# A change to a kernel

A Trainium2 kernel in raw Bass. Each change is traced through the code before it is run; then its result is given, and at the end why.

## The inputs

From the reference program:

~~~python
D_MODEL = 1024
BATCH = 1
SEQ = 1024
DEPTH = 1
D_MIX = D_MODEL
D_SGU = D_MIX // 2
SGU_GROUPS = 4
SGU_GROUP_DIM = D_SGU // SGU_GROUPS
CHUNK = 128
N_HEADS = 8
HEAD_DIM = (D_MIX - D_SGU) // N_HEADS
N_KV_HEADS = 2
GQA_GROUP = N_HEADS // N_KV_HEADS
ROT_DIM = HEAD_DIM // 4
ROPE_THETA = 500000.0
IDX_HEADS = 8
IDX_DIM = 64
TOPK_MAX = 256
Q_BLOCK = 128
D_FF = 4 * D_MODEL
EPS = 1e-6
COL_SIZES = (D_SGU, D_SGU,
             N_HEADS * HEAD_DIM,
             N_KV_HEADS * HEAD_DIM,
             N_KV_HEADS * HEAD_DIM,
             IDX_HEADS * IDX_DIM,
             IDX_DIM,
             IDX_HEADS)
D_IN = sum(COL_SIZES)
_first_inputs = first_inputs
_narrow_inputs = first_inputs
RWKV_WIDTH = D_MODEL // 2
RWKV_HEAD = 64
RWKV_HEADS = RWKV_WIDTH // RWKV_HEAD
DECAY_LORA = 64
AAA_LORA = 64
GATE_LORA = 128
LNX_EPS = 64e-5
DECAY_SCALE = math.exp(-0.5)
SSM_WIDTH = D_MODEL // 2
SSM_GROUP = 16
SSM_GROUPS = SSM_WIDTH // SSM_GROUP
SSM_STATE = 64
def setup_inputs(seed=0):
    out = dict(first_inputs(seed))
    for name, value in second_inputs(seed + 1).items():
        if name != "x":
            out[name + "_2"] = value
    return out
def setup_inputs(seed=0):
    import zlib
    import numpy as np
    out = dict(_drawn_inputs(seed))
    spreads = {}
    factors = {}
    for name, (base, spread) in spreads.items():
        noise = np.random.default_rng([zlib.crc32(name.encode()), seed]).standard_normal(out[name].shape)
        drawn = base * np.exp(spread * noise) if base else spread * noise
        out[name] = __import__('jax').numpy.asarray(drawn.astype(out[name].dtype))
    for name, factor in factors.items():
        out[name] = (out[name] * factor).astype(out[name].dtype)
    return out
~~~

## The kernel

This version passes the check below. Parts that the changes do not touch are left out, as marked.

~~~python
from contextlib import ExitStack
import numpy as np
import concourse.bass as bass
from concourse import mybir
P = 128
S = 1024
D = 1024
HALF = 512
KT = D // P
NT = S // P
D_SGU = 512
HEADS = 8
# ... lines 13 to 61 left out
        self.sem = nc.alloc_semaphore(name) if ctx is None else ctx.enter_context(nc.semaphore(name))
# ... lines 63 to 66 left out
    def __init__(self, of, base, every=1):
        self.sem, self.of, self.base, self.every = of.sem, of, base, every
    def at(self, count):
        return self.of.n + self.base + self.every * count
class Core:
# ... lines 72 to 76 left out
        self.ring = self.sbuf(ctx, "weight_ring", [P, RING, KT * P])
# ... lines 78 to 116 left out
    def shared_flag(self, name):
        if name not in self.shared:
            self.shared[name] = Signal(self.nc, self.ctx, name)
        return self.shared[name]
# ... lines 121 to 140 left out
        self.eng, self.of, self.n = eng, of, of.n
# ... lines 142 to 145 left out
    def wait(self, n=None):
# ... lines 147 to 151 left out
    sem, value = chain
# ... lines 153 to 159 left out
    dve.tensor_tensor(out=low[:, k, :], in0=x[:, k, :], in1=high[:, k, :].bitcast(F32), op=ALU.subtract) \
        .then_inc(K.tile_split.sem, 1)
def prefetch(sp, K, after, used0, total):
    if after is None:
        return
    weights, cols = after
    for last in range(total - RING, total):
        slot = last % RING
        sp.wait_ge(K.slab_used.sem, used0 + RING + last + 1)
        sp.dma_start(K.ring[:, slot, 0:cols], weights[slot]).then_inc(K.slab_loaded[slot].sem, 16)
def rms_norm(nc, K, ctx, src, tiles, out, gain, bias=None, add=None, size=None, eps="eps",
             side=None, store=None):
    size = size or tiles * P
    with ExitStack() as ctx:
        sq = K.sbuf(ctx, "squares", [P, 2, S])
        odd = K.sbuf(ctx, "odd_squares", [P, S])
        root = K.sbuf(ctx, "root", [P, S])
        pairs = tiles // 2
# ... lines 178 to 184 stand in the diff
                    if side:
                        sp.dma_start(side[0], side[1]).then_inc(K.load_done.sem, 16)
                        K.load_done.n += 16
                        sp.wait_ge(K.load_done.sem, K.load_done.n)
                    if store is not None:
                        for t in range(tiles):
                            sp.wait_ge(K.scaled.sem, scaled0 + t + 1)
                            sp.dma_start(store[:, t, :], out[:, t, :]).then_inc(K.store_done.sem, 16)
                        K.store_done.n += 16 * tiles
                        sp.wait_ge(K.store_done.sem, K.store_done.n)
            @block.scalar
            def _(act):
                for p in range(pairs):
                    if p >= 2:
                        act.wait_ge(K.sq_used.sem, used0 + p - 1)
                    act.activation(sq[:, p % 2, :], src[:, 2 * p, :], ACT.Square).then_inc(K.sq_ready.sem, 1)
                act.wait_ge(K.sq_used.sem, used0 + pairs)
                act.activation(root[:], K.psum[:, 4:6, :], ACT.Ln, scale=1.0 / size, bias=K.col(eps)) \
# ... lines 203 to 232 left out
                    to = src if add is not None else out
                    dve.scalar_tensor_tensor(out=to[:, t, :], in0=src[:, t, :], scalar=gain(t), in1=root[:],
                                             op0=ALU.mult, op1=ALU.mult).then_inc(K.scaled.sem, 1)
                    if add is not None and t % 2 == 0:
                        dve.wait_ge(K.scaled.sem, scaled0 + t + 1)
                        dve.tensor_tensor(out=out[:, t, :], in0=src[:, t, :], in1=add[:, t, :], op=ALU.add)
            if add is not None:
                @block.gpsimd
                def _(pool):
                    for t in range(1, tiles, 2):
                        pool.wait_ge(K.scaled.sem, scaled0 + t + 1)
                        pool.tensor_tensor(out=out[:, t, :], in0=src[:, t, :], in1=add[:, t, :], op=ALU.add)
    K.sq_ready.n += pairs
    K.odd_ready.n += pairs
    K.pair_summed.n += pairs
    K.sq_used.n += pairs
    K.root_ready.n += 1
    K.scale_ready.n += 1
# ... lines 251 to 257 stand in the diff
                sp.dma_start(to, of).then_inc(K.load_done.sem, 16)
                K.load_done.n += 16
            sp.wait_ge(K.load_done.sem, K.load_done.n)
TWO_PI_1 = 6.28125
TWO_PI_2 = float(np.float32(np.frombuffer(np.array(
    [np.frombuffer(np.float32(2 * np.pi - 6.28125).tobytes(), np.uint32)[0] & 0xFFFFF000],
    np.uint32).tobytes(), np.float32)[0]))
TWO_PI_3 = float(2 * np.pi - 6.28125 - TWO_PI_2)
MAGIC = 12582912.0
PI_IN = 3.1415925
def reduce_angle(dve, c, out, turns, angle, shift):
    c(dve.tensor_scalar(turns, angle, float(1 / (2 * np.pi)), shift, op0=ALU.mult, op1=ALU.add))
    c(dve.tensor_scalar(turns, turns, MAGIC, None, op0=ALU.add))
    c(dve.tensor_scalar(turns, turns, -MAGIC, None, op0=ALU.add))
    c(dve.scalar_tensor_tensor(out=out, in0=turns, scalar=-TWO_PI_1, in1=angle, op0=ALU.mult, op1=ALU.add))
    c(dve.scalar_tensor_tensor(out=out, in0=turns, scalar=-TWO_PI_2, in1=out, op0=ALU.mult, op1=ALU.add))
    c(dve.scalar_tensor_tensor(out=out, in0=turns, scalar=-TWO_PI_3, in1=out, op0=ALU.mult, op1=ALU.add))
    if shift:
        c(dve.tensor_scalar(out, out, float(shift * 2 * np.pi), None, op0=ALU.add))
    c(dve.tensor_scalar(out, out, PI_IN, -PI_IN, op0=ALU.min, op1=ALU.max))
def opening(nc, K, x, of, cos, sin, room, w_val):
# ... lines 279 to 281 left out
    with ExitStack() as ctx:
# ... lines 283 to 287 left out
        other_sign, step_of_row = (K.sbuf(ctx, name, [P, 1]) for name in ("sign_of_partner", "signed_step_of_row"))
        rows_again = turns[0:16, 0:P]
        rows_ready, step_ready = (K.flag(n).sem for n in ("rows_again_ready", "step_of_row_ready"))
        landed = [K.shared_flag(f"landed_{n}") for n in range(4)]
        landed0 = [f.n for f in landed]
        row_kept, w_val_landed = K.shared_flag("mod_row_kept"), K.shared_flag("w_val_landed")
        slab_added = K.shared_flag("mod_slab_added")
        used0, loaded0, load0 = K.slab_used.n + RING, [f.n for f in K.slab_loaded], K.load_done.n
        sq0, sq_used0, root0, dve0, act0, pe0 = (f.n for f in (K.sq_ready, K.sq_used, K.root_ready, K.dve_done,
                                                               K.act_done, K.pe_done))
        _, after = K.turn_of_ring()
        by_pe = [s for s in range(FIRST_BY_PE, LATER) if (s - FIRST_BY_PE) % 2 == 0 or s > FIRST_BY_PE + 2 * (ALTERNATE - 1)]
        by_dve = [s for s in range(LATER) if s not in by_pe]
        at = {}
        def wait_emptied(eng, s):
            if s in by_pe:
                eng.wait_ge(K.slab_used.sem, used0 + by_pe.index(s) + 1)
            else:
# ... lines 306 to 312 stand in the diff
                sp.dma_start(K.consts[:], K.dram["consts"]).then_inc(K.setup.sem, 16)
                sp.dma_start(pos_i[:], K.dram["positions"].broadcast_to([P, S])).then_inc(K.load_done.sem, 16)
                for half in range(2):
                    tiles = slice(4 * half, 4 * half + 4)
                    sp.dma_start(x[:, tiles, :], of[:, tiles, :]).then_inc(landed[half].sem, 16)
                for s in range(LATER):
                    if s >= RING:
                        wait_emptied(sp, s - RING)
                    sp.dma_start(K.ring[:, s % RING, :], K.dram["w_ada"][s]).then_inc(K.slab_loaded[s % RING].sem, 16)
                sp.dma_start(w_val, K.dram["w_val"]).then_inc(w_val_landed.sem, 16)
                weights, cols = after
                for slot in range(RING):
                    wait_emptied(sp, LATER - RING + slot)
                    sp.dma_start(K.ring[:, slot, 0:cols], weights[slot]).then_inc(K.slab_loaded[slot].sem, 16)
            @block.tensor
            def _(pe):
                def add_to_row(standing, moving, first, last):
                    for h in range(2):
# ... lines 331 to 455 left out
SCORED = [7, 6, 5, 4, 3, 2]
# ... lines 457 to 473 left out
def rotate_and_score(nc, K, x, parts, rot, cos, sin, packed, partner, score, val, w_idx, w_val, bits):
# ... lines 475 to 479 left out
    ahead, after = K.turn_of_ring()
    assert ahead
    steps = [(b, h) for b in SCORED for h in range(HEADS)]
    wide = HEADS * len([b for b in SCORED if b >= 4])
    pairs_by_tile = [sum(n for (t, _), n in PAIRS_BEFORE.items() if t == tile) for tile in range(N)]
    assert 2 * sum(pairs_by_tile) == len(steps)
    with ExitStack() as ctx:
# ... lines 487 to 491 left out
        landed = [K.shared_flag(f"landed_{n}") for n in range(4)]
        landed0 = [f.n for f in landed]
        mod_added, values_made, values_copied = K.shared_flag("mod_added"), K.pe_done, K.dve_done
        high0, split0, tile0, xhigh0, kept0 = K.slab_high.n, K.slab_split.n, K.tile_split.n, K.tile_high.n, K.acc_free.n + 2
        (rows_packed, swapped, times_sin, times_cos, rotated, scores_ready, relu_done, score_added, causal_done) = (
            K.flag(n).sem for n in ("rot_rows_packed", "rot_swapped", "rot_times_sin", "rot_times_cos", "rotated",
                                    "scores_ready", "relu_done", "score_added", "causal_done"))
        unpacked = K.shared_flag("rot_unpacked")
        unpacked0 = unpacked.n
        def two(bank):
            return psum[:, bank:bank + 2, :].rearrange("p b f -> p (b f)")
        def wait_used(eng, t):
            eng.wait_ge(K.slab_used.sem, used0 + t + 1)
        def wait_unpacked(eng, tiles):
            eng.wait_ge(unpacked.sem, unpacked0 + 32 * tiles)
        def first_bank(i):
            return 4 + 2 * (i % 2) if i < wide else 4 + i % 4
        def dots(i):
            n = (steps[i][0] + 1) * P
            return two(first_bank(i))[:, 0:n] if i < wide else psum[:, first_bank(i), 0:n]
# ... lines 512 to 518 stand in the diff
                    sp.wait_ge(K.slab_split.sem, split0 + t - RING + 1)
                    sp.dma_start(K.ring[:, t % RING, :], weights[t]).then_inc(K.slab_loaded[t % RING].sem, 16)
                def load_mod(q):
                    if q < FIRST_BY_RING:
                        if q >= 4:
                            sp.wait_ge(mod_added.sem, mod_added.n + q - 3)
                        sp.dma_start(slots[q % 4], K.dram["w_ada"][2 * KT + q]).then_inc(landed[q % 4].sem, 16)
                        return
                    slot = 2 + (q - FIRST_BY_RING) % 2
                    if q < FIRST_BY_RING + 2:
                        sp.wait_ge(K.slab_split.sem, split0 + RING + slot + 1)
                    else:
                        sp.wait_ge(mod_added.sem, mod_added.n + q - 1)
                    sp.dma_start(K.ring[:, slot, :], K.dram["w_ada"][2 * KT + q]).then_inc(K.slab_loaded[slot].sem, 16)
                for q in range(4):
                    load_mod(q)
                load(RING)
                asked = 4
                for t in range(N):
# ... lines 538 to 547 left out
            def _(pe):
# ... lines 549 to 562 left out
                pe.wait_ge(K.shared_flag("w_val_landed").sem, K.shared_flag("w_val_landed").n)
# ... lines 564 to 620 left out
            def _(pool):
# ... lines 622 to 633 left out
                            at = 2 * TURN * n + h * TURN
                            pool.dma_start(rot[h * HD:h * HD + TURN, t, :], packed[at:at + TURN, :]).then_inc(unpacked.sem, 16)
                def mask_own(b, fill, wait_for):
                    if wait_for:
                        pool.wait_ge(score_added, wait_for)
                    own = score[:, score_at(b) + b * P:score_at(b + 1)]
                    pool.affine_select(out=own, in_=own, pattern=[[-1, P]], compare_op=ALU.is_ge, fill=fill,
                                       base=0, channel_multiplier=1).then_inc(causal_done, 1)
                for bit in range(31):
                    pool.memset(bits[:, 0, bit:bit + 1], (2 << bit) - 1)
                    pool.memset(bits[:, 1, bit:bit + 1], 1 << bit)
                for g, tiles in enumerate(GROUPS):
                    for t in tiles:
                        pack(t)
                    unpack(g)
                pool.memset(score[:, 0:score_at(2)], 0.0).then_inc(causal_done, 1)
                pool.wait_ge(causal_done, 1)
                for b in (0, 1):
# ... lines 652 to 657 stand in the diff
                    dve.wait_ge(K.slab_high.sem, high0 + t + 1)
                    dve.tensor_tensor(out=w_low[:, t % 2, :], in0=K.ring[:, t % RING, :],
                                      in1=w_high[:, t % 2, :].bitcast(F32), op=ALU.subtract).then_inc(K.slab_split.sem, 1)
                def rotate(g):
                    tiles = GROUPS[g]
                    rows, other = slice(0, 2 * TURN * len(tiles)), partner
                    dve.wait_ge(rows_packed, 32 * (tiles[-1] + 1))
                    dve.stream_shuffle(other[rows], packed[rows, :], PARTNER).then_inc(swapped, 1)
                    dve.wait_ge(swapped, g + 1)
                    dve.tensor_tensor(out=packed[rows, :], in0=packed[rows, :], in1=cos[rows, :], op=ALU.mult).then_inc(times_cos, 1)
                    dve.tensor_tensor(out=other[rows], in0=other[rows], in1=sin[rows, :], op=ALU.mult).then_inc(times_sin, 1)
                    dve.wait_ge(times_cos, g + 1)
                    dve.wait_ge(times_sin, g + 1)
                    dve.tensor_tensor(out=packed[rows, :], in0=packed[rows, :], in1=other[rows], op=ALU.subtract).then_inc(rotated, 1)
                def copy_values(n):
                    dve.wait_ge(values_made.sem, values_made.n + n + 1)
                    dve.tensor_copy(val[:, n, :], psum[:, 4 + n % 4, 0:P])
                    dve.tensor_scalar(w_idx[:, n, :], psum[:, 4 + n % 4, P:P + HEADS], HEADS ** -0.5, None,
# ... lines 676 to 741 left out
def select_and_gate(nc, K, parts, merged, score, bits, rot, found, cos, sin, packed):
    high, low = parts
    zu = merged[:, 0:4, :]
    TILES = len(SCORED)
# ... lines 746 to 748 left out
    LEFT = (SCORED[NARROW] + 1) * P >> (FOLDS - 1)
    ours, theirs = slice(SIGNED, TILES), slice(0, SIGNED)
    slabs = 2 * RING
    ahead, after = K.turn_of_ring()
    assert ahead
    with ExitStack() as ctx:
# ... lines 755 to 768 left out
        step = ints("step_bits", [P, 31, TILES])
        w = K.sbuf(ctx, "w_spatial", [P, 4, P])
        bias = K.sbuf(ctx, "b_spatial", [P, 4, P])
        ms = K.sbuf(ctx, "mean_squares", [P, NT, 4])
        marks = K.sbuf(ctx, "marks", [P, (SCORED[NARROW] + 1) * P])[:]
        partner = K.sbuf(ctx, "rot_partners", [P, S])
        mixed = [rot[:, 2 + m // 2, m % 2 * HALF:(m % 2 + 1) * HALF] for m in range(4)] * 2
        mixed[6:8] = [merged[:, 4, m * HALF:(m + 1) * HALF] for m in range(2)]
        gated_squares = [rot[:, o, :] for o in GATED_SQUARES]
        gated_squared = K.sq_ready
        scrap = mixed[0]
        used0, loaded0, load0 = K.slab_used.n, [f.n for f in K.slab_loaded], K.load_done.n
        pool0, pe0 = K.pool_done.n, K.pe_done.n
        mod_made = K.shared_flag("mod_added")
        (slab_rounded, slab_split, token_ready, token_gelued, gate_gelued, squared, mean_made, power_set, inverted, normed, mask_made,
         mix_ready, mix_biased, test_made, signs_counted, narrow_folded, rows_packed, rotated) = (K.flag(n).sem for n in (
             "gate_slab_rounded", "gate_slab_split", "token_ready", "token_gelued", "gate_gelued", "gate_squared", "gate_mean",
             "minus_half_set", "gate_inverted", "gate_normed", "gate_mask_made", "mix_ready", "mix_biased", "test_made",
             "signs_counted", "narrow_folded", "last_rot_rows_packed", "last_rows_rotated"))
# ... lines 788 to 794 stand in the diff
                sp.dma_start(bias[:], K.dram["b_spatial"].broadcast_to([P, 4, P])).then_inc(K.load_done.sem, 16)
                for n, t in enumerate(LAST_ROTATED):
                    for h in range(2):
                        at, of = (2 * n + h) * TURN, h * HD
                        sp.dma_start(packed[at:at + TURN, :], rot[of:of + TURN, t, :]).then_inc(rows_packed, 16)
                        for u in range(2):
                            sp.dma_start(partner[at + 8 * u:at + 8 * u + 8, :], rot[of + 8 - 8 * u:of + 16 - 8 * u, t, :]) \
                                .then_inc(rows_packed, 16)
                for s in range(RING, slabs):
                    sp.wait_ge(K.slab_used.sem, used0 + s + 1)
                    sp.dma_start(K.ring[:, s % RING, :], K.dram["w_u"][s - RING]) \
                        .then_inc(K.slab_loaded[s % RING].sem, 16)
                prefetch(sp, K, after, used0, slabs)
                sp.wait_ge(rotated, 3)
                for n, t in enumerate(LAST_ROTATED):
                    for h in range(2):
                        at = (2 * n + h) * TURN
                        sp.dma_start(rot[h * HD:h * HD + TURN, t, :], packed[at:at + TURN, :]).then_inc(unpacked.sem, 16)
            @block.tensor
            def _(pe):
                def tokens(n, k, first, last):
                    slot, cols, at = k // 2, slice(k % 2 * D_SGU, (k % 2 + 1) * D_SGU), slice(n * P, (n + 1) * P)
# ... lines 817 to 895 left out
            def _(act):
# ... lines 897 to 922 left out
                def count_signs(i):
                    act.wait_ge(test_made, i + 1)
                    for j in range(SIGNED):
                        b = SCORED[j]
# ... lines 927 to 951 left out
            def _(pool):
                def fold_narrow(i):
                    b, before = SCORED[NARROW], FOLDS * folded.index(i)
# ... lines 955 to 1030 left out
            def _(dve):
# ... lines 1032 to 1043 left out
                def keys(j):
                    b = SCORED[j]
                    return score[:, score_at(b):score_at(b + 1)]
                def count_above(j, limit, op=ALU.is_ge):
                    if counted[j % 2]:
                        c.wait(counted[j % 2])
                    counted[j % 2] = c.step(dve.tensor_scalar(
                        above[:, j % 2, 0:(SCORED[j] + 1) * P], keys(j), limit, None, op0=op, op1=ALU.add,
# ... lines 1052 to 1091 left out
                for j in range(SIGNED):
                    limit = (SCORED[j] + 1) * P - 2 * TOPK + 1.0
# ... lines 1094 to 1149 left out
def attend(nc, K, rot, val, never, found, out, gated):
    LOGITS, TURNED, VALUES = 4, 2, 0
    COPIES, SUMS = 4, 4
    order = [1] + SCORED + [0]
# ... lines 1154 to 1168 left out
    with ExitStack() as ctx:
# ... lines 1170 to 1202 left out
            return (turned[:, (i // HEADS) % 2, k:k + width, u % 2, u // 2, :],
                    psum[:, TURNED + n % 2, 0:width * P].rearrange("p (k t) -> p k t", t=P))
        def copies_of(i, who):
            if not 0 <= i < len(steps):
                return []
            return [n for n in range(bank_of[(i, 0)], last_bank[i] + 1) if copier(n) == who]
        def logit_banks(i):
            if i < HEADS:
                return [LOGITS + 2 * (i % 2)]
            if steps[i][0] < 4:
                return [LOGITS + i % 4]
            return [LOGITS + 2 * (i % 2), LOGITS + 2 * (i % 2) + 1]
        bank_user, masked_first = {}, []
        for i in range(len(steps)):
            masked_first.append(max([bank_user.get(bank, -1) + 1 for bank in logit_banks(i)]))
            bank_user.update((bank, i) for bank in logit_banks(i))
        def wait_turned(eng, n):
            i = banks[n][0]
# ... lines 1221 to 1227 stand in the diff
                    half = gated[:, 3, h * HALF:(h + 1) * HALF]
                    pool.tensor_tensor(out=half, in0=out[:, 0, h * HALF:(h + 1) * HALF], in1=half, op=ALU.mult) \
                        .then_inc(K.pool_done.sem, 1)
                pool.memset(power[:], -0.5).then_inc(power_set, 1)
                for t in range(4):
                    if t == 3:
                        pool.wait_ge(gated_squared.sem, gated_squared.n + 1)
                    pool.tensor_scalar(gated[:, t, :], gated[:, t, :], K.col("g_out_sgu", t), None, op0=ALU.mult) \
                        .then_inc(gain_taken, 1)
                pool.wait_ge(gated_rooted.sem, gated_rooted.n + 2)
                for t in range(4):
                    pool.wait_ge(gain_taken, t + 1)
                    pool.tensor_tensor(out=gated[:, t, :], in0=gated[:, t, :], in1=gated_root, op=ALU.mult) \
                        .then_inc(gated_normed.sem, 1)
                pool.wait_ge(power_set, 1)
                for a in range(NT):
                    m = ms[:, a % 2:a % 2 + 1]
                    pool.wait_ge(mean_made, a + 1)
                    pool.tensor_tensor(out=m, in0=m, in1=power[:], op=ALU.pow).then_inc(inverted, 1)
            @block.tensor
            def _(pe):
# ... lines 1249 to 1309 left out
                for name in ("rot_unpacked", "rot_last_unpacked"):
                    pe.wait_ge(K.shared_flag(name).sem, K.shared_flag(name).n)
# ... lines 1312 to 1376 left out
            def _(dve):
# ... lines 1378 to 1380 left out
                def select(j, part):
                    s, n = never[:, score_at(SCORED[j]):score_at(SCORED[j] + 1)], (SCORED[j] + 1) * P
# ... lines 1383 to 1397 left out
                def mask(i):
                    b, u = steps[i]
                    a, n = i // HEADS, (b + 1) * P
                    if u == 0 and b in SCORED:
# ... lines 1402 to 1435 left out
                for i in range(len(steps) + 10):
# ... lines 1437 to 1444 left out
                    if i // HEADS < len(SCORED):
# ... lines 1446 to 1457 left out
def mix_and_ffn(nc, K, x_twin, room_twin, hid_twin, weights, x_from, w_up, w_down, gain, bias, first, x_dram, kept, out=None):
# ... lines 1459 to 1461 left out
    ahead, after = K.turn_of_ring()
# ... lines 1463 to 1484 left out
    order = []
# ... lines 1486 to 1503 left out
    with ExitStack() as ctx:
# ... lines 1505 to 1544 left out
        mix_squared, mix_added, residual_late = (K.shared_flag(n) for n in ("mix_squared", "mix_added", "residual_late"))
        (product, kept_by_act, relus_done, hidden_made, h_made, h_shifted, t_made, x_stored, w_added_up, seeded, c_made,
         t_hid, early_added, sq_made, acc_added, sq_summed, summed, log_made, root_made, tmp_made, added, stored, scaled) = (
            K.shared_flag(f"ffn_{n}") for n in (
# ... lines 1549 to 1551 left out
        p1_stored, weights_in, hidden_in, h11_stored = (
            [K.shared_flag(f"ffn_{n}_{b}") for b in range(many)]
# ... lines 1554 to 1601 left out
                return tiles(pairs, 8 + j - begin[X3_1])
            return sq_down[j % 4]
        def taken_first(j):
            if first and begin[X3_1] <= j < begin[Y_0E]:
                return None
            if first and begin[Y_0E] <= j < begin[Y_0E] + 4:
                return j - 4 - KT
            deep = 2 if first and j < begin[Y_0A] else 4
            return j - deep if j >= deep else None
        def wait_record(eng, i):
            if i >= 2:
                wait(eng, record_stored[i % 2], 32 * (i // 2))
        def w_high(n):
            return parts_operand[:, (n % 2) * KT * P:(n % 2 + 1) * KT * P]
        def w_low(n):
            return parts_operand[:, (2 + n % 2) * KT * P:(3 + n % 2) * KT * P]
        def down_weights(n):
            at = 2 * HALF if steps[n][0] == "p65" else 0
# ... lines 1620 to 1626 stand in the diff
                    slot = n % RING
                    wait(sp, w_split, n - RING + 1)
                    if n < MIX:
                        sp.dma_start(K.ring[:, slot, :], weights[n % KT]).then_inc(K.slab_loaded[slot].sem, 16)
                        return
                    m = n - MIX
                    sp.dma_start(K.ring[:, slot, 0:HALF], w_up[max(m - 1, 0)][:, HALF:2 * HALF]) \
                        .then_inc(K.slab_loaded[slot].sem, 16)
                    sp.dma_start(K.ring[:, slot, HALF:2 * HALF], w_up[min(m, PAIRS - 1)][:, 0:HALF]) \
                        .then_inc(K.slab_loaded[slot].sem, 16)
                def keep_x(h):
                    if first:
                        wait(sp, added, KT * (h + 1))
                    else:
                        wait(sp, added, KT * (h + 1))
                    sp.dma_start(x_kept[:, :, halves[h]], x[:, :, halves[h]]).then_inc(x_stored.sem, 16)
                def load_raw(i):
                    if i >= 2:
# ... lines 1645 to 2662 left out
def shift_and_features(nc, K, normed, h, parts, parts_dram, decay_dram, gate_dram, mag, s5_dram):
# ... lines 2664 to 2673 left out
    ahead, after = K.turn_of_ring()
# ... lines 2675 to 2692 left out
    with ExitStack() as ctx:
# ... lines 2694 to 2703 left out
        kk, norm, k_mod, b, run, tmp, rate, a, e0, e1 = (feature[:, n] for n in range(10))
        M, B = SSM_TILES, BLOCK
        dt, are, small, em, theta, turns, cos, sin, half, t0, t1, nr, ar, ai, rden, cr, ci = (
            buf(n, (P, M)) for n in (
                "dt", "are", "dt_are", "expm1", "theta", "theta_turns", "cos_theta", "sin_theta", "sin_half", "s5_t0",
                "s5_t1", "nr", "abar_re", "abar_im", "rden", "coef_re", "coef_im"))
# ... lines 2710 to 2725 left out
        win_turned, lag_made, stage_copied, skip_added, stage_stored, made_stored = (K.shared_flag(n) for n in (
            "s5_turned", "s5_lag_made", "s5_copied", "s5_skip_added", "s5_stage_stored", "s5_stored"))
        table_stored = K.shared_flag("s5_table_stored")
# ... lines 2729 to 2734 left out
        early = [K.shared_flag(f"landed_{g}") for g in range(2)]
        late = [K.shared_flag(f"landed_{2 + g}") for g in range(2)]
        decay_stored = K.shared_flag("decay_stored")
        gates_stored = [K.shared_flag(f"gate_stored_{g}") for g in ("even", "odd")]
        early0, late0, gates0 = ([f.n for f in x] for x in (early, late, gates_stored))
        def room_of(n):
            if n < 2:
                return 4 - 4 * n
            j, i = (n - 2) // 3, (n - 2) % 3
            return 1 + 3 * (j % 2) + i
        def at(g):
            return slice(g * HALF, (g + 1) * HALF)
        def rkv(j, g):
            base = 1 + 3 * (j % 2)
            return [zm[:, base + i, at(g)] for i in range(3)]
        def stage(t):
            return zm[:, t % 2, :]
        def banks(n):
            return psum[:, 2 * (n % 2):2 * (n % 2) + 2, :]
        def wait_used(eng, n):
            eng.wait_ge(K.slab_used.sem, used0 + n + 1)
        def wait_mixed(eng, n):
            eng.wait_ge(K.posted.sem, mixed0 + n + 1)
# ... lines 2758 to 2764 stand in the diff
                def done(event, ins):
                    assert c.step(ins) == dve_at[event]
                    c.wait()
                def split_w(n):
                    dve.wait_ge(K.slab_loaded[n % RING].sem, loaded0[n % RING] + 16 * (n // RING + 1))
                    if n >= 2:
                        wait_used(dve, n - 2)
                    split(dve, (K.slab_high.sem, high0 + n + 1), K.ring[:, n % RING, :], w_high[:, n % 2, :],
                          w_low[:, n % 2, :]).then_inc(K.slab_split.sem, 1)
                def mix(n):
                    t, to = SHIFT_ORDER[n], zm[:, room_of(n), 1:S]
                    dve.wait_ge(K.acc_free.sem, free0 + n + 1)
                    dve.scalar_tensor_tensor(out=to, in0=banks(n).rearrange("p b f -> p (b f)")[:, 0:S - 1],
                                             scalar=K.col("mu", t), in1=to, op0=ALU.mult, op1=ALU.add) \
                        .then_inc(K.posted.sem, 1)
                def rates_and_run(j, g):
                    k = rkv(j, g)[1]
                    wait_mixed(dve, 3 + 3 * j)
# ... lines 2783 to 2790 left out
                    done(("run", j, g), dve.tensor_tensor_scan(run[:, g, :], no_reset[:], rate[:, g, :], 0.0,
                                                               ALU.mult, ALU.add))
                    done(("before", j, g), dve.tensor_tensor(out=tmp[:, g, :], in0=run[:, g, :], in1=rate[:, g, :],
                                                             op=ALU.subtract))
# ... lines 2795 to 3228 left out
                    act.wait_ge(dve_sem, dve_at["before", j, g])
# ... lines 3230 to 3303 left out
def rwkv_chunks(nc, K, parts_dram, con, decay, y, bonus, gate, room, more_room, u_tokens, u_dram):
    H, LEVELS = HEADS, 4
    TURNS = 4
    with ExitStack() as ctx:
# ... lines 3308 to 3325 left out
        first_ends = K.shared_flag("landed_0")
# ... lines 3327 to 3352 left out
        psum = K.psum
        ROWS = (slice(0, HD), slice(HD, P))
        QUADRANTS = ((0, 0), (1, 1), (0, 1), (1, 0))
        def flat(x):
            return x.rearrange("p a d -> p (a d)")
        def by_odd(x):
            return x.rearrange("p (j o) t -> p o j t", o=2)
        def two_banks(bank):
            return psum[:, bank:bank + 2, 0:WT * CH]
        def lower(i):
            return con[:, 5 + i, :].bitcast(U32).unsqueeze(1).broadcast_to([P, H, CH])
        def upper(i):
            return con[:, 11 + i, :].bitcast(U32).unsqueeze(1).broadcast_to([P, H, CH])
        def bank_heads(bank, n=HD):
            return psum[:, bank, :].rearrange("p (h t) -> p h t", t=n)
        def tokens(n):
            return slice(n * P, (n + 1) * P)
        def chunk(c):
# ... lines 3371 to 3377 stand in the diff
                sp.dma_start(parts[:, 0, BETA_END:], parts_dram[0, :, BETA_END:]).then_inc(first_ends.sem, 16)
                for n in range(1, NT):
                    if n >= 2:
                        sp.wait_ge(rho_made, n - 1)
                    sp.dma_start(parts[:, n % 2], parts_dram[n]).then_inc(loaded[n % 2], 16)
                    if n == 1:
                        sp.dma_start(u_dram, u_tokens).then_inc(K.store_done.sem, 16)
                sp.wait_ge(K.store_done.sem, K.store_done.n + 16)
                for odd in range(2):
                    sp.wait_ge(loaded[odd], 16 * (NT // 2))
            @block.tensor
            def _(pe):
                def pair(n, rows, first, j, c):
                    at = (2 * j + c) * P
                    return parts[rows, n % 2, first:first + 2].rearrange("p c j t -> p (c j t)")[:, at:at + P]
                def beta(n, rows, j, c):
                    at = 2 * j * P + (c + 1) * CH
                    return parts[rows, n % 2, BETA:BETA + 2].rearrange("p c j t -> p (c j t)")[:, at:at + CH]
# ... lines 3396 to 3924 left out
                        off_diagonal(n + 1)
    first_ends.n += 16
    K.store_done.n += 16
BLOCK = 8
PW = BLOCK + 1
N_MASKS = (N_R - S) // P
def u2_tokens(nc, K, parts, room, con, decay, decay_dram):
    high, low = parts
    used0, loaded0 = K.slab_used.n, [f.n for f in K.slab_loaded]
    ahead, after = K.turn_of_ring()
    assert ahead and WT == RING
    with ExitStack() as ctx:
        K.sbuf(ctx, "gates_under_way", [P, 2 * S - 18 * CH])
        w_high = K.sbuf(ctx, "u_weight_high", [P, WT, KT * P], F32R)
        K.sbuf(ctx, "table_under_way", [P, 7, S])
        w_low = K.sbuf(ctx, "u_weight_low", [P, WT, KT * P], F32R)
        gates_stored = [K.shared_flag(f"gate_stored_{g}") for g in ("even", "odd")]
        table_stored = K.shared_flag("s5_table_stored")
# ... lines 3943 to 3949 stand in the diff
                chunk_decay = decay_dram.rearrange("k (j o) c -> o k j c", o=2)
                for f in gates_stored:
                    sp.wait_ge(f.sem, f.n)
                for half, rows in enumerate((slice(0, HD), slice(HD, P))):
                    for at, to in ((0, 2 - 2 * half), (2, 2 * half), (4, 4)):
                        many = 2 if at < 4 else N_MASKS - 4
                        sp.dma_start(con[rows, to:to + many], masks[rows, at:at + many, half * CH:(half + 1) * CH]) \
                            .then_inc(K.load_done.sem, 16)
                    sp.dma_start(decay[rows], chunk_decay[half]).then_inc(K.load_done.sem, 16)
                prefetch(sp, K, after, used0, WT)
                sp.wait_ge(table_stored.sem, table_stored.n + 16)
                sp.wait_ge(K.load_done.sem, load0 + 128)
            @block.vector
            def _(dve):
                for n in range(WT):
                    dve.wait_ge(K.slab_loaded[n].sem, loaded0[n] + 16)
                for k in range(KT):
                    at = slice(k * P, (k + 1) * P)
# ... lines 3968 to 4002 left out
def rwkv_output(nc, K, out, y, parts, g_a, gate_dram, s5, s5_dram, u_dram):
    N, B = KT, BLOCK
    _, table, q, win_t, toeplitz = s5
    win_dram, table_dram, q_dram, lag_dram = s5_dram
    weights = K.dram["w_rwkv_proj"]
    high, low = parts
    psum = K.psum
    used0, loaded0 = K.slab_used.n + RING, [f.n for f in K.slab_loaded]
    high0, split0, tile0, xhigh0 = K.slab_high.n, K.slab_split.n, K.tile_split.n, K.tile_high.n
    free0, gated0, load0, pool0 = K.acc_free.n + 2, K.posted.n + 2, K.load_done.n, K.pool_done.n
    ahead, after = K.turn_of_ring()
    assert ahead
    LOADS = 2 + 2 * B
    with ExitStack() as ctx:
        w_high = K.sbuf(ctx, "weight_high", [P, 2, WT * P], F32R)
        w_low = K.sbuf(ctx, "weight_low", [P, 2, WT * P], F32R)
        landed = [K.shared_flag(f"landed_{n}") for n in range(4)]
        landed0 = [f.n for f in landed]
        def banks(n):
# ... lines 4022 to 4028 stand in the diff
                    tiles = slice(4 * half, 4 * half + 4)
                    sp.dma_start(g_a[:, tiles, :], gate_dram[tiles].rearrange("t p s -> p t s")).then_inc(landed[half].sem, 16)
                for n in range(RING, N):
                    sp.wait_ge(K.slab_split.sem, split0 + n - RING + 1)
                    sp.dma_start(K.ring[:, n % RING, 0:WT * P], weights[n]).then_inc(K.slab_loaded[n % RING].sem, 16)
                sp.wait_ge(K.pool_done.sem, pool0 + 1)
                lag = lag_dram.rearrange("p g n (s f) -> p g (n s) f", f=P)
                for m in range(B):
                    for g in range(2):
                        sp.dma_start(toeplitz[16 * m:16 * m + 16, g, :, (B - 1 - m) * 16:], lag[:, g, :, 0:(m + 1) * 16]) \
                            .then_inc(K.load_done.sem, 16)
                sp.dma_start(win_t, win_dram.rearrange("p o n (s f) -> p o (n s) f", f=P)).then_inc(K.load_done.sem, 16)
                sp.wait_ge(K.tile_split.sem, tile0 + WT)
                sp.dma_start(y[:].rearrange("p t s -> p (t s)"), u_dram).then_inc(K.load_done.sem, 16)
                sp.dma_start(table, table_dram).then_inc(landed[2].sem, 16)
                sp.dma_start(q, q_dram).then_inc(landed[3].sem, 16)
                prefetch(sp, K, after, K.slab_used.n, N)
                sp.wait_ge(K.load_done.sem, load0 + 16 * LOADS)
# ... lines 4047 to 4097 left out
                    (landed[1], 16)):
        f.n += many
    for n in range(N):
        K.slab_loaded[n % RING].n += 16
def ssm_blocks(nc, K, s5, u, y):
    mag, table, q, win_t, toeplitz = s5
    N, B, QUADS = SSM_TILES, BLOCK, SSM_TILES // 4
    psum = K.psum
    with ExitStack() as ctx:
        u_t = K.sbuf(ctx, "u_by_block", [P, 2, N, P])
        t = K.sbuf(ctx, "turned_inputs", [P, 4, 4, P])
        run = K.sbuf(ctx, "scanned", [P, 2, 4, P])
        x = K.sbuf(ctx, "states", [P, 2, 2, 4, P])
        y_tok = K.sbuf(ctx, "y_by_token", [P, 2, B, 4, 2, 16])
        idle = K.sbuf(ctx, "idle", [P, 1])
        (u_turned, u_copied, v_ready, out_ready, out_copied, y_turned, y_made) = (K.flag(n).sem for n in (
            "u_turned", "u_turned_copied", "state_inputs_ready", "outputs_ready", "outputs_copied", "outputs_turned",
            "ssm_y_made"))
        at = {}
# ... lines 4117 to 4123 stand in the diff
                for b in range(2):
                    ready = c.step(dve.memset(x[:, b, :, :, 0:1], 0.0))
                for four in range(QUADS):
                    tiles = slice(4 * four, 4 * four + 4)
                    er, ei = table[:, 0, tiles, :], table[:, 1, tiles, :]
                    if four == 0:
                        dve.wait_ge(table_landed.sem, table_landed.n + 16)
                    dve.wait_ge(v_ready, four + 1)
                    v_re, v_im = (psum[:, 2 * (four % 2) + o, :].rearrange("p (s f) -> p s f", s=4) for o in range(2))
                    for m, (v, e) in enumerate(((v_re, er), (v_im, ei), (v_im, er), (v_re, ei))):
                        if four:
                            c.wait(at["states", four - 1, 1])
                        c.step(dve.tensor_tensor(out=t[:, m], in0=v, in1=e, op=ALU.mult))
                    at["turned", four] = c.n
                    c.wait(c.n - 2)
                    c.step(dve.tensor_tensor(out=t[:, 0], in0=t[:, 0], in1=t[:, 1], op=ALU.add))
                    c.wait(c.n - 1)
                    c.step(dve.tensor_tensor(out=t[:, 2], in0=t[:, 2], in1=t[:, 3], op=ALU.subtract))
                    for o in range(2):
# ... lines 4143 to 4260 left out
def combine(nc, K, ya, yb, ys, gate, gate_dram):
# ... lines 4262 to 4264 left out
    high0, split0, xhigh0, tile0 = K.slab_high.n, K.slab_split.n, K.tile_high.n, K.tile_split.n
    loaded0 = [f.n for f in K.slab_loaded]
    landed = [K.shared_flag(f"landed_{n}") for n in range(4)]
    landed0 = [f.n for f in landed]
    psum = K.psum
    weights = [K.dram["w_glu"][n // 2 + KT * (n % 2)] for n in range(N)]
    ahead, after = K.turn_of_ring()
    assert ahead
    def bias(t, half):
        return K.col("b_glu", t + half * KT)
    def halves(x):
        return x.rearrange("p (b f) -> p b f", b=2)
    with ExitStack() as ctx:
        stage = K.sbuf(ctx, "sigmoid", [P, 2, S])
        w_high = K.sbuf(ctx, "weight_high", [P, 2, width], F32R)
        w_low = K.sbuf(ctx, "weight_low", [P, 2, width], F32R)
        high, low = K.pair(ctx, "ys", [P, WT, S])
        gated, mixed, half_ready, half_passed = (K.flag(n).sem for n in (
# ... lines 4283 to 4289 stand in the diff
                    sp.dma_start(gate[:, 2 * q:2 * q + 2, :], gate_dram[:, 2 * q:2 * q + 2, :]).then_inc(landed[q].sem, 16)
                load_gate(0)
                for n in range(RING, N):
                    if n % 2 == 0 and n < RING + 6:
                        load_gate((n - RING) // 2 + 1)
                    sp.wait_ge(K.slab_split.sem, split0 + n - RING + 1)
                    sp.dma_start(K.ring[:, n % RING, 0:width], weights[n]).then_inc(K.slab_loaded[n % RING].sem, 16)
                prefetch(sp, K, after, used0, N)
            @block.tensor
            def _(pe):
                def product(n, h, k, left, x, first, last):
                    return pe.matmul(acc(n)[:, h, :], left[:, n % 2, k * P:(k + 1) * P], x[:, k, h * HALF:(h + 1) * HALF],
                                     start=first, stop=last)
                def slab(n):
                    if n >= ACCS:
                        pe.wait_ge(K.acc_free.sem, accfree0 + n - ACCS + 1)
                    pe.wait_ge(K.slab_split.sem, split0 + n + 1)
                    for k in range(WT):
# ... lines 4308 to 4399 left out
def build(nc, dram):
    with ExitStack() as ctx:
        K = Core(nc, ctx, dram)
        full, narrow = KT * P, WT * P
        K.ring_order = [
            (dram["w_ada"], full), ([dram["w_rot"][t] for t in ROT_ORDER], full), (dram["w_v"], full),
            (dram["w_out"], full), ([dram["w_shift"][t] for t in SHIFT_ORDER], full), (dram["w_u2"], full),
            (dram["w_rwkv_proj"], narrow), ([dram["w_glu"][n // 2 + KT * (n % 2)] for n in range(2 * KT)], narrow),
            (dram["w_out2"], full),
        ]
        K.passing = []
        x_t = dram["x"].rearrange("(t p) s -> p t s", p=P)
        merged, merged_operand = K.twin(ctx, "merged", [P, KT, S])
        with ExitStack() as proj:
# ... lines 4414 to 4418 left out
            found = K.sbuf(proj, "found_bits", [P, len(SCORED)], I32)
# ... lines 4420 to 4557 left out
        block = (r // (2 * n) == c // (2 * n)) & (r // n == c // n + 1)
# ... lines 4559 to 4594 left out
~~~

## The check

Each version is built for the chip and then run in the instruction-level simulator with its race detector on. The run must end, and the outputs must be finite and agree with the reference within bounds. A version can fail by a data race, a semaphore race, a deadlock, NaN or inf, wrong values, a read of memory that it has not written, or a refusal by the build. The simulator fills memory that was never written with NaN and refuses most reads of bytes that still belong to an earlier tile.

## Change 1, to the kernel above

~~~diff
--- before.py
+++ after.py
@@ -178,7 +178,7 @@
         odd0, pair0 = K.odd_ready.n, K.pair_summed.n
         sq0, used0, root0, scale0, scaled0 = (K.sq_ready.n, K.sq_used.n, K.root_ready.n,
                                               K.scale_ready.n, K.scaled.n)
-        with nc.Block() as block:
+        with nc.Block(no_gpsimd_drain=True) as block:
             if side or store is not None:
                 @block.sync
                 def _(sp):
@@ -251,7 +251,7 @@
     K.scaled.n += tiles
     K.act_done.n += tiles if bias is not None else 0
 def move(nc, K, pairs):
-    with nc.Block() as block:
+    with nc.Block(no_gpsimd_drain=True) as block:
         @block.sync
         def _(sp):
             for to, of in pairs:
@@ -306,7 +306,7 @@
                 eng.wait_ge(slab_added.sem, by_dve.index(s) + 1)
         def wait_slab(eng, s):
             eng.wait_ge(K.slab_loaded[s % RING].sem, loaded0[s % RING] + 16 * (s // RING + 1))
-        with nc.Block() as block:
+        with nc.Block(no_gpsimd_drain=True) as block:
             @block.sync
             def _(sp):
                 sp.dma_start(K.cols[:], K.dram["cols"]).then_inc(K.setup.sem, 16)
@@ -512,7 +512,7 @@
         def relu(i):
             n = (steps[i][0] + 1) * P
             return rot[:, N - 2 + i % 2, 0:n] if i < wide else rot[:, N - 1, i % 2 * HALF:i % 2 * HALF + n]
-        with nc.Block() as block:
+        with nc.Block(no_gpsimd_drain=True) as block:
             @block.sync
             def _(sp):
                 def load(t):
@@ -652,6 +652,7 @@
                     mask_own(b, AWAY, 0)
                 for a, b in enumerate(SCORED):
                     mask_own(b, FAR, HEADS * (a + 1))
+                pool.wait_ge(causal_done, 3 + len(SCORED))
             @block.vector
             def _(dve):
                 def split_w(t):
@@ -788,7 +789,7 @@
         unpacked, turned_rows = K.shared_flag("rot_last_unpacked"), slice(0, 2 * TURN * len(LAST_ROTATED))
         def half_of(t, part):
             return part[:, t // 2, (t % 2) * HALF:(t % 2 + 1) * HALF]
-        with nc.Block() as block:
+        with nc.Block(no_gpsimd_drain=True) as block:
             @block.sync
             def _(sp):
                 sp.dma_start(w[:], K.dram["w_spatial"]).then_inc(K.load_done.sem, 16)
@@ -1221,7 +1222,7 @@
             eng.wait_ge(p_turned, n + 1)
             if i >= 2 * HEADS:
                 eng.wait_ge(pv_ready, i // HEADS - 1)
-        with nc.Block() as block:
+        with nc.Block(no_gpsimd_drain=True) as block:
             @block.gpsimd
             def _(pool):
                 for h in range(2):
@@ -1620,7 +1621,7 @@
             return w_raw[n % 3][:, at:at + 2 * HALF]
         def residual(h, t):
             return x[:, t, halves[h]]
-        with nc.Block() as block:
+        with nc.Block(no_gpsimd_drain=True) as block:
             @block.sync
             def _(sp):
                 def load(n):
@@ -2758,7 +2759,7 @@
         def steps_of(n):
             j, i = (n - 4) // 3, (n - 4) % 3
             return (j, i) if n >= 4 and j < WT else (None, None)
-        with nc.Block() as block:
+        with nc.Block(no_gpsimd_drain=True) as block:
             @block.vector
             def _(dve):
                 c = Chain(dve, K.dve_done)
@@ -3371,7 +3372,7 @@
             return slice(c * CH, (c + 1) * CH)
         def per_head(x):
             return x.unsqueeze(2).broadcast_to([P, WT, P])
-        with nc.Block() as block:
+        with nc.Block(no_gpsimd_drain=True) as block:
             @block.sync
             def _(sp):
                 sp.dma_start(parts[:, 0, 0:BETA_END], parts_dram[0, :, 0:BETA_END]).then_inc(loaded_even, 16)
@@ -3943,7 +3944,7 @@
         load0 = K.load_done.n
         stage = room[:, 0:WT, :].rearrange("p t (n m c) -> p (t n) m c", m=BLOCK, c=16)
         high0, split0, ready0, copied0 = K.slab_high.n, K.slab_split.n, K.pe_done.n, K.act_done.n
-        with nc.Block() as block:
+        with nc.Block(no_gpsimd_drain=True) as block:
             @block.sync
             def _(sp):
                 masks = K.dram["r_consts"][:, 0:N_R - S].rearrange("p (k t) -> p k t", t=P)
@@ -4022,7 +4023,7 @@
             return psum[:, 2 * (n % 2):2 * (n % 2) + 2, :]
         def wait_used(eng, n):
             eng.wait_ge(K.slab_used.sem, used0 + n + 1)
-        with nc.Block() as block:
+        with nc.Block(no_gpsimd_drain=True) as block:
             @block.sync
             def _(sp):
                 for half in range(2):
@@ -4117,7 +4118,7 @@
         table_landed, q_landed = K.shared_flag("landed_2"), K.shared_flag("landed_3")
         def fours(x):
             return x.rearrange("p s f -> p (s f)")
-        with nc.Block() as block:
+        with nc.Block(no_gpsimd_drain=True) as block:
             @block.vector
             def _(dve):
                 c = Chain(dve, K.dve_done)
@@ -4283,7 +4284,7 @@
             "glu_gated", "glu_mixed", "last_half_ready", "last_half_passed"))
         def acc(n):
             return psum[:, 2 * (n % ACCS):2 * (n % ACCS) + 2, :]
-        with nc.Block() as block:
+        with nc.Block(no_gpsimd_drain=True) as block:
             @block.sync
             def _(sp):
                 def load_gate(q):
~~~

### Trace

1. Hunks in order.
   - `rms_norm`: the Block gains `no_gpsimd_drain=True`. Pool work there is `out[:, t, :]` for odd `t`, only when `add` is given.
   - `move`: flag; only `block.sync` is printed.
   - `opening`: flag; `K.setup`, `K.load_done`, `landed`, `slab_loaded`.
   - `rotate_and_score`: flag; pool touches `rot`, `packed`, `bits`, `score`, `unpacked`, `causal_done`.
   - Same function: new `pool.wait_ge(causal_done, 3 + len(SCORED))`.
   - `select_and_gate`: flag; pool section `fold_narrow` and more.
   - `attend`: flag; pool touches `gated`, `power`, `ms`.
   - `mix_and_ffn`, `shift_and_features`, `rwkv_chunks`, `u2_tokens`, `rwkv_output`, `ssm_blocks`, `combine`: flag.
   No shape, bank, index or allocation changes.

2. By its name, the flag removes the drain of the Pool engine at block end. The Trainium skill ("PSUM") says a drain waits for the engine to go fully idle, while an increment on an engine instruction fires on completion. So a Pool write that no semaphore covers could still be open when the next block starts. Each Pool instruction with no later counted one is the place to look.

3. `rotate_and_score`, the added wait. Is 9 reachable? `SCORED = [7, 6, 5, 4, 3, 2]`, so the target is 3 + 6 = 9. The increments are:
   - `pool.memset(score[:, 0:score_at(2)], 0.0).then_inc(causal_done, 1)` makes 1.
   - `for b in (0, 1)` with `mask_own(b, AWAY, 0)` makes 2 and 3.
   - Six trips of `mask_own(b, FAR, HEADS * (a + 1))` make 4 to 9.
   `causal_done` comes from `K.flag`, and the passing `pool.wait_ge(causal_done, 1)` counts it from zero. Every printed increment precedes the new wait on the same queue, so 9 arrives and is met exactly.

4. Can the new wait close a cycle? The first scored mask waits `score_added >= 8`, the middle one (a=3) 32, the last 48. These waits existed already. The new one stands after the last mask and holds back no Pool instruction that another engine needs inside this block. No deadlock follows.

5. Do the `bits` memsets remain open? `pool.memset(bits[:, 0, bit:bit + 1], ...)` runs for bit 0 to 30 with no increment. They precede the counted score memset and masks. The skill's GPSIMD page says instruction completion needs all eight cores, while each core begins the next instruction only when its share of the previous is done. Completion of a later full-width instruction therefore implies the earlier memsets completed on every core. `affine_select` covers [P, P], so all cores take part. Reaching 9 covers `bits[:, 0, 30]` and `bits[:, 1, 30]` too, before `select_and_gate` receives them.

6. The last mask, b=2, writes `score[:, score_at(2):score_at(2)+...]`'s own block. In the next block `keys(j)` reads `score` on Vector. Without the drain that read would have nothing printed behind it; with value 9 met before Pool leaves the block, the block boundary carries the order. This is the block where masks finish last, and the suspicion ends there.

7. Pool DMAs from `unpack`: `pool.dma_start(rot[...], packed[...]).then_inc(unpacked.sem, 16)`. Does value 9 cover them? No: a DMA completes by its own semaphore. The readers use `wait_unpacked`, and `attend` has `pe.wait_ge(K.shared_flag(name).sem, K.shared_flag(name).n)` for `rot_unpacked` and `rot_last_unpacked`. For the source side, the next block's Sync overwrites `packed[at:at + TURN, :]`. Whether the last group's DMA was waited on before then lies in left-out lines 549 to 620. The scorer's need for rotated tiles makes a wait plausible, but that line is not visible.

8. `attend`, Pool section. Two trips multiply into `gated[:, 3, half]` and increment `K.pool_done`. `power` increments `power_set`, and Pool waits for 1. Gains for t=0..3 increment `gain_taken`; each is waited on with `pool.wait_ge(gain_taken, t + 1)`, 1 to 4. Products increment `gated_normed.sem`, a signal with a carried count. The last eight, `tensor_tensor(out=m, ...).then_inc(inverted, 1)`, make `inverted` 1 to 8 on `ms[:, a % 2]`; the last is a=7, slot 1. Since it comes after all gated products, a consumer's wait for 8 proves them too. That wait is in left-out lines, but the normalised attention output needs the value within the block.

9. `rms_norm`. With `add` given, `pool.tensor_tensor(out=out[:, t, :], ...)` for t = 1, 3, 5, 7 has no `then_inc`. Without a drain, t=7 of that output is open at the block's end and a next block's reader would race. Is `add` given anywhere? No call is printed. The residual additions printed in `mix_and_ffn` use their own signals (`ffn_` names, `added`), so this branch may be unused. With `add=None` the `if add is not None:` guard creates no Pool section. This stays the main open risk.

10. `move`, `opening`: Sync still waits for `K.load_done` in `move`; printed `opening` lines show counted DMAs only, and Sync DMAs are unaffected by a Pool drain. `u2_tokens` prints Sync and Vector, with Sync ending on `load0 + 128`: 2 halves × (3 mask loads + 1 decay) × 16 = 128, consistent.

11. `rwkv_output`: Sync waits `K.pool_done >= pool0 + 1` before loading `toeplitz`, so that Pool work is counted. `rwkv_chunks`, `ssm_blocks`, `combine`, `mix_and_ffn`, `shift_and_features`, `select_and_gate`: any Pool sections are left out in whole or in part; printed lines there use counted steps.

12. Weighing. No printed line shows a certain failure. A data race is the only natural one, through the uncounted Pool addition in `rms_norm` or an unseen Pool tail. Values, space and semaphore totals do not change. The riskiest new access is Vector's read of `score` and `bits` in `select_and_gate`, closed by `pool.wait_ge(causal_done, 3 + len(SCORED))`. The forecast is a pass.

Verdict before the run: it passes the check (chance of passing: 74 in 100).

### Result

The version failed with a data race.

~~~text
RaceCondition: Single-core race (core 0)
WRITE(rot_rows) without proper synchronization with prior op READ(rot_rows) that updates rot_unpacked to 176, but this WRITE only waited on rot_unpacked >= 160. Both are SDMA packets (numbered per (queue, engine) ring, over the whole run, in the order their producers registered them): prior is packets on SWDGE queue 0 (qPoolDynamic) engines 0,1,2,3,4,5,6,7,8,9,10,11,12,13,14,15 (#26 on engine 0); current is packets on HWDGE queue of SP (qSPDynamicHW) engines 0,1,2,3,4,5,6,7,8,9,10,11,12,13,14,15 (#70 on engine 0): different DMA queues, and nothing but a waited semaphore orders packets across q [cut]
Prior Instruction I-1422 :  PL DMACopy wait:S[rotated]>=3 out=[dt.float32@q_k_qi_ki_set+5120:[[10240, 16], [1, 1024]]] in=[dt.float32@rot_rows_set:[[1024, 16], [1, 1024]]] queue=qPoolDynamic mode=Copy oob_is_err=True cce_op=AluOpType.bypass single_packet=False ant_dge_precooked=False  update:S[rot_unpacked]+=16
Current Instruction I-1803 :  SP DMACopy out=[dt.float32@rot_rows_set:[[1024, 16], [1, 1024]]] in=[dt.float32@q_k_qi_ki_set+8192:[[10240, 16], [1, 1024]]] queue=qSPDynamicHW mode=Copy oob_is_err=True cce_op=AluOpType.bypass single_packet=False ant_dge_precooked=False  update:S[last_rot_rows_packed]+=16
~~~

## Trying a fix

Step 7 found the place: Sync's I-1803 overwrites `packed` without being ordered after the read of it by I-1422, the eleventh `unpack` DMA (176 = 11 × 16); only 160 was awaited. Pool must await every unpack before leaving, protecting all engines. Step 9's uncounted `rms_norm` addition likewise needs its drain.

~~~diff
--- before.py
+++ after.py
@@ -178,6 +178,6 @@
         odd0, pair0 = K.odd_ready.n, K.pair_summed.n
         sq0, used0, root0, scale0, scaled0 = (K.sq_ready.n, K.sq_used.n, K.root_ready.n,
-                                              K.scale_ready.n, K.scaled.n)
-        with nc.Block(no_gpsimd_drain=True) as block:
+                                               K.scale_ready.n, K.scaled.n)
+        with nc.Block(no_gpsimd_drain=add is None) as block:
             if side or store is not None:
                 @block.sync
@@ -654,4 +654,5 @@
                     mask_own(b, FAR, HEADS * (a + 1))
                 pool.wait_ge(causal_done, 3 + len(SCORED))
+                wait_unpacked(pool, sum(len(tiles) for tiles in GROUPS))
             @block.vector
             def _(dve):
~~~

The wait stands after all unpack DMAs are issued, so it covers both their reads of `packed` and their writes of `rot` before the next block. It assumes 32 increments per tile of `GROUPS`, as `wait_unpacked` does; a left-out exception could make it deadlock. `rms_norm` keeps the drain only when `add` is given. No buffer or semaphore is added. A second unseen Pool tail in another block remains the main risk. Chance of passing: 84 in 100.

The patched version passed the check.

The run confirms that awaiting every unpack closes the race; the patched version was not run on a chip. For the reported race the wait adds more order than needed: the block's end waits for the copies, where a wait in Sync before its first write to `packed` would do. Whether other accesses of the next block, such as those to `rot`, also need the copies finished rests on left-out lines. "likewise needs its drain" is not proven: whether `add` is given rests on left-out lines, no run tested that hunk alone, and it gives up part of the change.

## Why change 1 failed

The same copies stand in the passing kernel; there the Pool drain at the end of the block protected them, by inference from the change. A chip may therefore overwrite rows still to be read (not run); how often is unknown.

The trace in hindsight. Step 7 asked the right question: "For the source side, the next block's Sync overwrites `packed[at:at + TURN, :]`." It then settled on "makes a wait plausible". The printed SP body of `select_and_gate` has no `rot_unpacked` wait before that write. Among the printed lines the full-count wait stands in `attend`, `for name in ("rot_unpacked", "rot_last_unpacked")`, one phase later. `wait_unpacked` takes a count of tiles, so it could wait for fewer than all tiles.

Step 2 narrowed the search to Pool instructions with no later counted one. An increment that no engine waits on before the overwrite leaves the same gap.

Step 12 dropped step 7's open point, called a data race natural only through `rms_norm` or an unseen Pool tail, and named `score` and `bits` as the riskiest access. The fault lies on `packed`. The `rms_norm` addition of step 9 stays open: the patched version keeps the drain wherever `add` is given, so its pass does not show whether the addition would race without one. The counts of 9 and 128 in steps 3 and 10 are right.

To carry over. When a block-end Pool drain is removed, list the DMAs that Pool issued as well as its compute instructions, and for each find what orders its completion before anyone overwrites its source or reads or overwrites its destination. For a DMA against another queue or a compute engine a wait on its full semaphore count does that, or, for a DMA that Pool issued, an explicit Pool drain. A wait on a compute semaphore covers a DMA only where the instruction that raises it was itself ordered after that DMA's completion.
